# Moving the pool-mix projections of m = 4–7 (first half) out of attention, with pooling as steps in the second gate phase

A Trainium2 kernel in Tile, reviewed for correctness before it was run.

## The reference

~~~python
import math
import jax, jax.numpy as jnp
from jax import lax
import numpy as np
D_MODEL = 1024
BATCH = 1
SEQ = 2048
DEPTH = 1
N_Q_HEADS = 16
N_KV_HEADS = 2
HEAD_DIM = 64
Q_GROUP = N_Q_HEADS // N_KV_HEADS
ATTN_WIDTH = N_Q_HEADS * HEAD_DIM
KV_WIDTH = N_KV_HEADS * HEAD_DIM
WINDOW = 128
BLOCK = 128
NEG_INF = -1e30
NUM_BUCKETS = 32
MAX_DISTANCE = 128
POOL_WINDOWS = (2, 4, 8, 16)
N_POOL_GROUPS = 4
POOL_WIDTH = D_MODEL
POOL_GROUP_WIDTH = POOL_WIDTH // N_POOL_GROUPS
DEEPNORM_ALPHA = (2 * DEPTH) ** 0.25
DEEPNORM_BETA = (8 * DEPTH) ** -0.25
LN_EPS = 1e-5
SPLITS = (ATTN_WIDTH, KV_WIDTH, KV_WIDTH, ATTN_WIDTH, POOL_WIDTH, POOL_WIDTH, D_MODEL, D_MODEL)
IN_WIDTH = sum(SPLITS)
kernel_name = "hybrid_swa_sink_pool_deepnorm_adaln"
def layer_norm(x, gain, bias):
    xf = x.astype(jnp.float32)
    mu = jnp.mean(xf, axis=-1, keepdims=True)
    var = jnp.mean(jnp.square(xf - mu), axis=-1, keepdims=True)
    y = (xf - mu) * lax.rsqrt(var + LN_EPS)
    return (y * gain.astype(jnp.float32) + bias.astype(jnp.float32)).astype(x.dtype)
def t5_causal_bucket(dist):
    max_exact = NUM_BUCKETS // 2
    is_small = dist < max_exact
    d = jnp.maximum(dist, 1).astype(jnp.float32)
    large = max_exact + (jnp.log(d / max_exact) / math.log(MAX_DISTANCE / max_exact)
                         * (NUM_BUCKETS - max_exact)).astype(jnp.int32)
    large = jnp.minimum(large, NUM_BUCKETS - 1)
    return jnp.where(is_small, dist, large)
def band_structure(n_blocks, rel_bias):
    q_loc = jnp.arange(BLOCK)[:, None]
    k_loc = jnp.arange(2 * BLOCK)[None, :]
    dist = q_loc + BLOCK - k_loc
    in_window = (dist >= 0) & (dist < WINDOW)
    key_exists = (jnp.arange(n_blocks)[:, None, None] > 0) | (k_loc[None] >= BLOCK)
    mask = in_window[None] & key_exists
    bucket = t5_causal_bucket(jnp.maximum(dist, 0))
    bias = rel_bias.astype(jnp.float32)[bucket]
    bias = jnp.transpose(bias, (2, 0, 1)).reshape(N_KV_HEADS, Q_GROUP, BLOCK, 2 * BLOCK)
    return mask, bias
def sliding_window_sink_attention(q, k, v, sinks, bias, mask):
    B, S, _ = q.shape
    nb = S // BLOCK
    qb = q.reshape(B, nb, BLOCK, N_KV_HEADS, Q_GROUP, HEAD_DIM)
    def band(t):
        t = t.reshape(B, S, N_KV_HEADS, HEAD_DIM)
        t = jnp.pad(t, ((0, 0), (BLOCK, 0), (0, 0), (0, 0)))
        t = t.reshape(B, nb + 1, BLOCK, N_KV_HEADS, HEAD_DIM)
        return jnp.concatenate([t[:, :-1], t[:, 1:]], axis=2)
    kb, vb = band(k), band(v)
    logits = jnp.einsum('bnqhgd,bnkhd->bnhgqk', qb, kb).astype(jnp.float32) * (HEAD_DIM ** -0.5) + bias
    logits = jnp.where(mask[None, :, None, None], logits, NEG_INF)
    sink = jnp.broadcast_to(sinks.astype(jnp.float32).reshape(N_KV_HEADS, Q_GROUP, 1, 1),
                            logits.shape[:-1] + (1,))
    probs = jax.nn.softmax(jnp.concatenate([logits, sink], axis=-1), axis=-1)[..., :-1]
    out = jnp.einsum('bnhgqk,bnkhd->bnqhgd', probs.astype(v.dtype), vb)
    return out.reshape(B, S, ATTN_WIDTH)
def multiscale_causal_pool(u):
    B, S, _ = u.shape
    ug = u.reshape(B, S, N_POOL_GROUPS, POOL_GROUP_WIDTH).astype(jnp.float32)
    cs = jnp.concatenate([jnp.zeros((B, 1, N_POOL_GROUPS, POOL_GROUP_WIDTH), jnp.float32),
                          jnp.cumsum(ug, axis=1)], axis=1)
    outs = []
    for gi, w in enumerate(POOL_WINDOWS):
        csg = cs[:, :, gi]
        lo = jnp.pad(csg, ((0, 0), (w - 1, 0), (0, 0)))[:, :S]
        count = jnp.minimum(jnp.arange(1, S + 1), w).astype(jnp.float32)[None, :, None]
        outs.append((csg[:, 1:] - lo) / count - ug[:, :, gi])
    return jnp.stack(outs, axis=2).astype(u.dtype)
def setup_inputs(seed: int = 0) -> dict:
    key = jax.random.key(seed)
    ks = jax.random.split(key, 16)
    f32 = jnp.float32
    n = lambda k, shape: jax.random.normal(k, shape, f32)
    return {
        "x": n(ks[0], (BATCH, SEQ, D_MODEL)),
        "c": n(ks[1], (BATCH, D_MODEL)),
        "rel_bias": 0.5 * n(ks[2], (NUM_BUCKETS, N_Q_HEADS)),
        "w_ada": 0.1 * D_MODEL ** -0.5 * n(ks[3], (DEPTH, D_MODEL, 3 * D_MODEL)),
        "b_ada": 0.01 * n(ks[4], (DEPTH, 3 * D_MODEL)),
        "w_in": D_MODEL ** -0.5 * n(ks[5], (DEPTH, D_MODEL, IN_WIDTH)),
        "sinks": n(ks[6], (DEPTH, N_Q_HEADS)),
        "w_pool_mix": POOL_GROUP_WIDTH ** -0.5 * n(ks[7], (DEPTH, N_POOL_GROUPS, POOL_GROUP_WIDTH, POOL_GROUP_WIDTH)),
        "pool_scale": 1.0 + 0.1 * n(ks[8], (DEPTH, POOL_WIDTH)),
        "w_attn_proj": DEEPNORM_BETA * ATTN_WIDTH ** -0.5 * n(ks[9], (DEPTH, ATTN_WIDTH, D_MODEL)),
        "w_pool_proj": DEEPNORM_BETA * POOL_WIDTH ** -0.5 * n(ks[10], (DEPTH, POOL_WIDTH, D_MODEL)),
        "w_out": DEEPNORM_BETA * D_MODEL ** -0.5 * n(ks[11], (DEPTH, D_MODEL, D_MODEL)),
        "ln_gain": 1.0 + 0.02 * n(ks[12], (DEPTH, D_MODEL)),
        "ln_bias": 0.02 * n(ks[13], (DEPTH, D_MODEL)),
    }
def reference(x, c, rel_bias, w_ada, b_ada, w_in, sinks, w_pool_mix, pool_scale,
              w_attn_proj, w_pool_proj, w_out, ln_gain, ln_bias):
    B, S, _ = x.shape
    mask, bias = band_structure(S // BLOCK, rel_bias)
    offsets = [int(o) for o in np.cumsum(SPLITS)[:-1]]
    for l in range(DEPTH):
        mod = jax.nn.silu(c) @ w_ada[l] + b_ada[l]
        shift, scale, gate = jnp.split(mod, 3, axis=-1)
        u = x * (1.0 + scale[:, None, :]) + shift[:, None, :]
        h = u @ w_in[l]
        q, k, v, a_gate, p_in, p_gate, m_a, m_p = jnp.split(h, offsets, axis=-1)
        a = sliding_window_sink_attention(q, k, v, sinks[l], bias, mask) * jax.nn.silu(a_gate)
        a = a @ w_attn_proj[l]
        p = jnp.einsum('bsgc,gcd->bsgd', multiscale_causal_pool(p_in), w_pool_mix[l]).reshape(B, S, POOL_WIDTH)
        p = (p * pool_scale[l]) * jax.nn.silu(p_gate)
        p = p @ w_pool_proj[l]
        y = jax.nn.sigmoid(m_a) * a + jax.nn.sigmoid(m_p) * p
        y = (y @ w_out[l]) * (1.0 + gate[:, None, :])
        x = layer_norm(DEEPNORM_ALPHA * x + y, ln_gain[l], ln_bias[l])
    return x
_drawn_inputs = setup_inputs
def setup_inputs(seed=0):
    import zlib
    import numpy as np
    out = dict(_drawn_inputs(seed))
    spreads = {}
    factors = {'c': 4.439,
     'rel_bias': 8.0,
     'w_ada': 4.447,
     'b_ada': 8.0,
     'sinks': 8.0,
     'pool_scale': 7.063,
     'w_attn_proj': 3.191,
     'ln_gain': 2.89,
     'ln_bias': 2.747}
    for name, (base, spread) in spreads.items():
        noise = np.random.default_rng([zlib.crc32(name.encode()), seed]).standard_normal(out[name].shape)
        drawn = base * np.exp(spread * noise) if base else spread * noise
        out[name] = __import__('jax').numpy.asarray(drawn.astype(out[name].dtype))
    for name, factor in factors.items():
        out[name] = (out[name] * factor).astype(out[name].dtype)
    return out
~~~

## The kernel before

This version passed the check below.

Parts that the change does not touch are left out, as marked.

~~~python
import math
from contextlib import ExitStack
from itertools import cycle
import numpy as np
import concourse.bass as bass
import concourse.tile as tile
from concourse import mybir
from concourse.masks import make_identity
from concourse._compat import with_exitstack
F32 = mybir.dt.float32
F32R = mybir.dt.float32r
AF = mybir.ActivationFunctionType
ALU = mybir.AluOpType
PSUM = bass.MemoryType.PSUM
DRAM = bass.MemoryType.DRAM
P = 128
D = 1024
S = 2048
KT = D // P
CH = 512
NCH = S // CH
NB = CH // P
HEADS = 16
HD = 64
WIN = 128
BUCKETS = 32
MAX_DIST = 128
BIG = 1.0e30
ALPHA = 2.0 ** 0.25
EPS = 1e-5
POOL_W = (2, 4, 8, 16)
ET = 256
WIDE = 64
TQ, TK, TV, TAG, TPG, TMA, TMP = 0, 8, 9, 10, 18, 26, 34
# ... lines 35 to 71 left out
):
    nc = tc.nc
    pe, act, dve, pool, sp = (Ordered(tc, e) for e in (nc.tensor, nc.scalar, nc.vector, nc.gpsimd, nc.sync))
    dp = ctx.enter_context(tc.tile_pool(name="dp", bufs=1, space=DRAM))
    cp = ctx.enter_context(tc.tile_pool(name="cp", bufs=1))
    ps = ctx.enter_context(tc.tile_pool(name="ps", bufs=1, space=PSUM))
    wp = ctx.enter_context(tc.tile_pool(name="wp", bufs=1))
    def set_tile(pl, n):
        return pl.tile([P, 4, 2, CH], F32R, tag=f"set_{n}", name=f"set_{n}")
    sets = {n: set_tile(cp, n) for n in ("B11", "T1", "B21")}
    ident = cp.tile([P, P], F32, name="ident")
    mod = cp.tile([P, 24], F32, name="mod")
    nsink = cp.tile([P, HEADS], F32, name="nsink")
    psc = cp.tile([P, KT], F32, name="psc")
    carry = cp.tile([P, KT, 16], F32, name="carry")
    fix = cp.tile([P, 4, 16], F32, name="fix")
    mhalf = cp.tile([P, 1], F32, name="mhalf")
    warm = cp.tile([P, 1], F32, name="warm")
    own = cp.tile([P, 2, P], mybir.dt.int8, name="own")
    mask = cp.tile([P, P], F32, name="mask")
    wmix_d = dp.tile([KT, P, KT, P], F32, name="wmix_d")
    k_d = dp.tile([2, P, 2, P + 2 * CH], F32, name="k_d")
    v_d = dp.tile([2, P, 2 * NB, P], F32, name="v_d")
    k_end_d = dp.tile([P, 2, P], F32, name="k_end_d")
    v_end_d = dp.tile([P, P], F32, name="v_end_d")
    v_last_d = dp.tile([P, P], F32, name="v_last_d")
    dv_d = dp.tile([2, P, 2 * NB, P], F32, name="dv_d")
    e_d = dp.tile([HEADS, ET], F32, name="e_d")
    e_rep = dp.tile([P, HEADS, ET], F32, name="e_rep")
    gate_d = dp.tile([KT, P], F32, name="gate_d")
    set_names = ("B11", "T1", "T2", "B21", "T3", "B22", "T4", "B12")
    KEPT = ("T1", "T2", "T3", "B22")
    def set_store(name):
        return {n: dp.tile([2, P, 2, CH], F32, name=f"{name}_{n}") for n in set_names}
    u1_d = set_store("u1")
    wo_d = set_store("wo")
    ain_d = [set_store(f"ain{s}") for s in range(2)]
    pin_d = [set_store(f"pin{s}") for s in range(2)]
    gates_d = {n: dp.tile([2, KT, 2, P, CH], F32, name=f"{n}_d") for n in ("ag", "pg", "ma", "mp")}
    y_d = dp.tile([2, KT, 2, P, CH], F32, name="y_d")
    def cols(t, n):
        return t[:, n * CH : (n + 1) * CH]
    def as32(ap):
        return ap.bitcast(F32)
    def low(engine, dst, src, hi):
        engine.tensor_tensor(dst, src, as32(hi), ALU.subtract)
    def mm(*args, **kw):
        pe.matmul(*args, **kw)
    def mm3(acc, whi, wlo, uhi, ulo, start, stop, **kw):
        mm(acc, whi, uhi, start=start, stop=False, **kw)
        mm(acc, whi, ulo, start=False, stop=False, **kw)
        mm(acc, wlo, uhi, start=False, stop=stop, **kw)
    def bank(tag="mm"):
        return ps.tile([P, CH], F32, tag=tag, bufs={"mm": 4, "lg": 2, "pt": 1, "pv": 1}[tag], name=tag)
    class Pools:
        def __init__(self, name, **bufs):
            self.name, self.bufs, self.turns = name, bufs, {}
        def __enter__(self):
            self.stack = ExitStack()
            self.t = self.stack.enter_context(tc.tile_pool(name=self.name, bufs=1, reuse_waits="tile"))
# ... lines 132 to 134 left out
        def weights(self):
            return wp.tile([P, 4, CH], F32, tag="W", bufs=2, name="W")
        def last(self, own):
            return (self.t if own else wp).tile([P, CH], F32, tag="A22", bufs=2, name="A22")
        def split(self):
            return wp.tile([P, D], F32R, tag="wset", bufs=4, name="w_set")
        def turn_of(self, ring):
            return next(self.turns[ring]) if ring in self.turns else None
        def spare(self, dt=F32, ring="spare"):
            room = self.turn_of(ring)
            if room is not None:
                return room
            return self.t.tile([P, D], dt, tag="spare", bufs=self.bufs["spare"], name="spare")
        def c(self, name="c", dt=F32, tag="c"):
            return self.t.tile([P, CH], dt, tag=tag, bufs=self.bufs[tag], name=name)
        def p(self, name):
            return self.c(name, tag="p")
    def split_set(name, i, src, n=1, eng=None):
# ... lines 153 to 159 left out
        low(d, lo, src, hi)
    def put(q, store, name, i, src):
        q.dma_start(store[name][i // 2, :, i % 2, :], src)
    def sums_to(ph, store, i, load, work=None, eng=pool):
        b = []
        def x(r, c):
            return b[r][:, c * CH : (c + 1) * CH]
        def fetch():
            b.extend((ph.spare(), ph.spare()))
            b.reverse()
# ... lines 170 to 190 left out
        return sorted(todo, key=lambda t: t[0])
    def load_raw(store, i):
        def load(x, r):
            for c in range(2):
                sp.dma_start(cols(x, c), store[(("B11", "B12"), ("B21", "B22"))[r][c]][i // 2, :, i % 2, :])
        return load
    class Quad:
        def __init__(self, srcs, consume, ahead=None):
            self.srcs, self.consume, self.ahead = srcs, consume, ahead
        def load(self, ph, own, q=nc.sync, e=nc.gpsimd):
# ... lines 201 to 211 left out
            if e is not None:
                self.sum1(e)
        def load_raw(self, ph):
            self.w, self.a22 = ph.weights(), ph.last(False)
            sp.dma_start(self.a22, self.srcs[1][:, CH:])
# ... lines 217 to 219 left out
        def mid(self, e=nc.gpsimd):
            x = self.w
            e.tensor_tensor(x[:, 1, :], x[:, 1, :], x[:, 0, :], ALU.subtract)
            e.tensor_tensor(x[:, 2, :], x[:, 0, :], x[:, 2, :], ALU.subtract)
        def late(self, e=nc.gpsimd):
            x = self.w
            e.tensor_tensor(x[:, 3, :], x[:, 3, :], x[:, 1, :], ALU.subtract)
        def first(self):
            return self.w[:, 0:2]
        def second(self):
            return self.w[:, 1::2]
        def third(self):
# ... lines 232 to 245 left out
    def half_split(ph, raw):
# ... lines 247 to 250 left out
        return hi, lo
    def product(acc, w, name, first=False, i0=0, i1=4):
        t = sets[name]
        hi, lo = w
# ... lines 255 to 387 left out
    now, due = [0], []
    def defer(ticks, f):
        due.append((now[0] + ticks, len(due), f))
    def run_due(every=False):
# ... lines 392 to 395 left out
    def ring(ph, groups, opened, hooks, nxt, after, by_pairs=False):
# ... lines 397 to 417 left out
        return result
    def steps(hooks, groups, start, todo):
        sizes = [5 * len(g) + 2 * len(n) for g, n in zip(groups, groups[1:] + [[]])]
        for offset, f in todo:
# ... lines 422 to 426 left out
    PLAN = (
# ... lines 428 to 430 left out
    SPLIT_AT = (2, 3, 4, 5, 8, 9, 11, 12, 13, 14, 15, 16, 17, 18)
    FETCH_AT = {"B11": -2, "T1": -1, "T2": 3, "B21": 8, "T3": 10, "B22": 12, "T4": 13}
    def set_steps(ph, store):
        todo = []
        def raw(name, half):
            return as32(sets[name][:, 2 * half : 2 * half + 2, 1, :])
        def fetch(name, half):
            sp.dma_start(raw(name, half), store[name][half])
        def split(name, half):
# ... lines 440 to 446 left out
    def planned(hooks, ph, store, last, pending={}, groups=()):
        if last:
            pending["steps"] = set_steps(ph, store)
        for p, f in pending["steps"]:
            if (p < 14) == last:
                at = (-1, p) if last else (0, p - 14)
                if p < 0:
                    at = (-2, 14 + p) if len(groups) > 1 else (-1, 0)
                hooks.setdefault(at, []).append(f)
        return hooks
    def kv_quad(s):
        vts = []
        def consume(ph, mi, t, src):
            if mi == 0:
                if t == 0:
                    place_kv(ph)
# ... lines 463 to 466 left out
            else:
                vt = ph.c("vt")
                nc.scalar.copy(vt, src)
                vts.append((t, vt))
        def turn(ph, i):
            turn_v(ph, s, *sorted(vts, key=lambda v: v[0])[i])
        return Quad((win[TK], win[TV]), consume), turn
    qs = {}
    def take_q(m, t, src, a=nc.scalar, d=nc.vector):
        x = qs[m, t] = qs_tile(m % 2, t)
        for h in range(2):
            r = h * HD
            a.activation(x[r : r + HD, h, :], src[r : r + HD, :], AF.Copy, scale=-0.125)
        for h in range(2):
            r, o = h * HD, (1 - h) * HD
            d.scalar_tensor_tensor(
                x[o : o + HD, h, :], src[r : r + HD, :], -0.125, as32(x[r : r + HD, h, :]), ALU.mult, ALU.subtract
            )
    def q_quad(m):
        return Quad((win[TQ + m], win[TQ + m + 1]), lambda ph, mi, t, src: take_q(m + mi, t, src))
    def mix_quad(m):
        return Quad((mix_row(m), mix_row(m + 1)), None)
    def mix_row(m):
        return wmix_d[m].rearrange("p k d -> p (k d)")
    def gate_quad(s, name, base, m, kind):
        def consume(ph, mi, t, src):
            g = ph.c("sig")
            if kind:
                nc.scalar.activation(g, src, AF.Silu)
                if kind == "scaled":
                    nc.vector.tensor_scalar(g, g, psc[:, m + mi : m + mi + 1], None, ALU.mult)
            else:
                nc.scalar.copy(g, src)
            defer(2, lambda: sp.dma_start(gates_d[name][s, m + mi, t], g))
        return Quad((win[base + m], win[base + m + 1]), consume)
    def wide(ph, i):
        return ph.t.tile([P, D], F32, tag=f"wide{i}", bufs=1, name=f"wide{i}")
    def gates_ahead(name, s, m, raw):
        g = {}
        def ahead(ph, turn):
            for mi, t in (((0, 0), (1, 1)), ((0, 1), (1, 0)))[turn]:
                x = g[mi, t] = ph.c("g")
                sp.dma_start(x, gates_d[name][s, m + mi, t])
                if raw:
                    wait = {(0, 0): 2, (1, 1): 3, (0, 1): 2, (1, 0): 4}[mi, t]
                    defer(wait, lambda x=x: nc.scalar.activation(x, x, AF.Sigmoid))
        return g, ahead
    unused = []
    def use_up(left=0):
        while len(unused) > left:
            unused.pop(0)()
    def two_behind(use):
        def consume(ph, mi, t, src):
            use_up(1)
            unused.append(lambda: use(ph, mi, t, src))
        return consume
    def attn_quad(s, m):
        g, ahead = gates_ahead("ma", s, m, True)
        def consume(ph, mi, t, src):
            k = m + mi
            if k not in ta:
# ... lines 528 to 530 left out
    def pool_quad(s, m):
        gates, ahead = gates_ahead("mp", s, m, True)
        def consume(ph, mi, t, src):
            g = gates.pop((mi, t))
            dve.tensor_tensor(g, src, g, ALU.mult)
# ... lines 536 to 544 left out
    def norm_row(ph, row, z):
        def small(name):
            return ph.t.tile([P, 1], F32, tag=name, bufs=2, name=name)
        total, mean, down, rs = (small(x) for x in ("total", "mean", "down", "rs"))
        def sums():
            act.activation(z, z, AF.Copy, accum_out=total)
        def squares():
# ... lines 552 to 589 left out
    def out_quad(k):
        def consume(ph, mi, n, src):
            row = k + mi
            z, n_done = zs[row]
# ... lines 594 to 635 left out
    def take_dv(t):
        nonlocal dv
        if t == 0:
            dv = kvp.tile([P, 2 * NB, P], F32R, tag="dv", name="dv")
        return dv
    def take_k(ph, s, t, kp):
        c0 = P + t * CH
        for kv in range(2):
            rows = slice(kv * HD, kv * HD + HD)
            dst = kvp.tile([P, 2, CH], F32R, tag="dv", name="k1") if kv else kk[:, :, c0 : c0 + CH]
            for half in (kv, 1 - kv):
                to = slice(half * HD, half * HD + HD)
                nc.scalar.copy(dst[to, 0, :], kp[rows, :])
                low(nc.vector, dst[to, 1, :], kp[rows, :], dst[rows, 0, :])
            if kv:
                sp.dma_start(k_d[s, :, :, c0 : c0 + CH], as32(dst))
            elif s == 0 and t == 1:
                sp.dma_start(k_end_d, as32(dst[:, :, CH - P :]))
    def load_kv(s):
        if s:
            sp.dma_start(as32(kk[:, :, 0:P]), k_end_d)
            sp.dma_start(as32(vv[:, 0]), v_end_d)
    def bias_rows():
        room = cp.tile([P, 4 * D], F32, tag="set_T2", name="head_T2")
# ... lines 660 to 662 left out
        for b in range(BUCKETS):
            ds = np.nonzero(bk == b)[0]
            if len(ds) == 0:
                continue
            lo_t, hi_t = 127 - int(ds[-1]), 127 - int(ds[0])
            n = hi_t - lo_t + 1
            assert n == len(ds)
            pool.tensor_scalar(
                et[:, lo_t : hi_t + 1], rel[:, b : b + 1].to_broadcast([HEADS, n]), -1.0, None, ALU.mult
            )
        pool.tensor_copy(et[:, P:], et[:, 0:P])
        pool.dma_start(e_d, et)
    def spread_bias(j):
        act.dma_start(e_rep[:, 2 * j : 2 * j + 2, :], e_d[2 * j : 2 * j + 2, :].partition_broadcast(P))
    def attention(ph, s, fills, post, opened):
        tp = ph.t
        run_due(True)
        quads = [q for _, _, q in fills] + post
        K = len(fills)
        def ld(name, src, bufs):
            x = tp.tile([P, CH], F32, tag=name, bufs=bufs, name=name)
            sp.dma_start(x, src)
            return x
        def bias_tile(j):
            bt = tp.tile([P, 2, P], F32, tag="bt", bufs=2, name="bt")
            e_src = e_rep[:, 2 * j : 2 * j + 2, :]
            sp.dma_start(bt, bass.AP(e_src.tensor, e_src.offset + P - 1, [[HEADS * ET - 1, P], [ET, 2], [1, P]]))
            return bt
        now_n, coming = [0], []
        def later(n, f):
            coming.append((max(n, now_n[0]), len(coming), f))
        def run_coming(every=False):
            ready = sorted((x for x in coming if every or x[0] <= now_n[0]), key=lambda x: x[:2])
            for x in ready:
                coming.remove(x)
            for x in ready:
                x[2]()
        def pool_sums(m, t, acc):
            g = m // 2
            w = POOL_W[g]
            vb = tp.tile([P, 16 + CH], F32, tag="vb", bufs=2, name="vb")
            act.copy(vb[:, 16:], acc)
            act.copy(vb[:, 0:16], carry[:, m, :])
            act.copy(carry[:, m, :], acc[:, CH - 16 :])
            cur, k, c0 = vb, 1, 16
            while k < w:
                last = 2 * k == w
                lo_t = 16 - (w - 2 * k)
                if last:
                    nx = tp.tile([P, CH], F32, tag="fin", bufs=2, name="fin")
                    dst = nx
                else:
                    nx = tp.tile([P, 16 + CH], F32, tag=f"nxt{k % 3}", bufs=1, name="nxt")
                    dst = nx[:, lo_t:]
                pool.tensor_tensor(dst, cur[:, lo_t:], cur[:, lo_t - k : 16 + CH - k], ALU.add)
                cur, k = nx, 2 * k
            if s == 0 and t == 0:
                pool.tensor_tensor(cur[:, 0:16], cur[:, 0:16], fix[:, g, :], ALU.mult)
# ... lines 721 to 724 left out
        def take_p(m, t, acc):
            n = max(now_n[0], pool_free[1] + 1, pool_free[0] + 3)
            pool_free[:] = pool_free[1], n
            wait = 1 if POOL_W[m // 2] < 8 else 2
            own = (m % 2, t) == (0, 1)
            x = []
            def first():
                x.append(ld("pg", gates_d["pg"][s, m, t], 2))
                x.extend(pool_sums(m, t, acc))
            def second():
                pg, p, copied = x
                dve.scalar_tensor_tensor(
                    p, p, 1.0 / POOL_W[m // 2], copied if own else acc, ALU.mult, ALU.subtract
                )
                pool.tensor_tensor(p, p, pg, ALU.mult)
                later(n + wait + 1, lambda: keep_raw(pin_d[s], m, t, p))
            later(n + wait, second)
            if own:
                free_b[0] = n
            if n == now_n[0]:
                first()
            else:
                later(n, first)
        def take_gate(name, m, t, src, kept):
            x = src
            if not kept:
                x = tp.tile([P, CH], F32, tag="raw", bufs=1, name="raw")
                act.copy(x, src)
            later(now_n[0], lambda: sp.dma_start(gates_d[name][s, m, t], x))
        def take(x, mi, t, src, kept=False):
            kind, m, _ = fills[x]
            if kind == "mix":
                take_p(m + mi, t, src)
            elif kind == "q":
                n = 8 * (m - 2 + mi) + NB * t + NB - 1
                if kept and n > now_n[0]:
                    later(n, lambda: take_q(m + mi, t, src, act, dve))
                else:
                    take_q(m + mi, t, src, act, dve)
            else:
                take_gate(kind, m + mi, t, src, kept)
        seq = []
        for x in range(K):
            seq += [(x, "T2"), (x, "B21"), (x, "T3"), (x, "B22"), (x + 1, "B11"), (x, "T4"), (x + 1, "T1")]
        seq += [(K + 1, "B11"), (K + 1, "T1")]
        splits = {}
        for i in range(len(seq)):
            lead = 2 if seq[i] == (K + 1, "B11") else 3
            splits.setdefault(i - lead, []).append(i)
        made, st = {}, {0: [*opened[0][:2], None, None]}
        on_dve = set()
        for x, (kind, m, _) in enumerate(fills):
            if kind == "mix" and POOL_W[m // 2] >= 8:
                on_dve |= {(x, "T3"), (x, "T4"), (x + 1, "T2"), (x + 1, "T3")}
        stores = {}
        def split(i):
            x, name = seq[i]
            q = quads[x]
            again = s == 1 and 0 < x < K
            if name == "B11" and x > 1 and not again:
                q.sum1(pool)
            w = ph.split()
            hi, lo = made[i] = w[:, 0:CH], w[:, CH:]
            if 0 < x < K and name in KEPT:
                if again:
                    sp.dma_start(as32(w), kept[x, name])
                    return
                d = kept[x, name] = dp.tile([P, D], F32, name=f"kept_{x}_{name}")
                stores[max(i - 1, 0)] = lambda: sp.dma_start(d, as32(w))
            act.copy(hi, q.block(name))
            low(dve if name == "T1" or (x, name) in on_dve else pool, lo, q.block(name), hi)
            if name == "T1":
                q.mid(pool)
            elif name == "B21" and not again:
                q.late(pool)
        def begun(i):
            x, name = seq[i]
            if i in stores:
                stores.pop(i)()
            if name == "T1":
                st[x][1] = bank()
                if x < K:
                    later(free_b[0], lambda: seed(x))
                    if free_b[0] < now_n[0]:
                        run_coming()
            if name == "B11":
                st[x] = [bank(), None, None, None]
                if x < K and (s == 0 or x + 1 >= K):
                    quads[x + 1].load(ph, False, sp, None)
                elif x < K:
                    quads[x + 1].load_raw(ph)
            if (x, name) == (K - 1, "B22"):
                quads[K + 1].load(ph, False, sp, None)
            for j in splits.get(i, ()):
                split(j)
        def seed(x):
            st[x][2] = bank()
            act.copy(st[x][2], st[x][0])
        def ended(i):
            x, name = seq[i]
            if x >= K or name == "B11":
                return
            a, b, c, p5 = st[x]
            if name == "T1":
                p5 = st[x][3] = tp.tile([P, CH], F32, tag="p5", bufs=2, name="p5")
                act.copy(p5, b)
            elif name == "B21":
                take(x, 0, 0, a)
            elif name == "B22":
                take(x, 0, 1, b)
            elif name == "T4":
                take(x, 1, 0, c)
                take(x, 1, 1, p5, True)
        closing = []
        def close():
            while closing:
                x, name = closing.pop()
                _, b, c, p5 = st[x]
                dve.tensor_tensor(b if name == "T2" else p5, c, p5, ALU.add)
        def filling():
            for i, (x, name) in enumerate(seq):
                begun(i)
                if name in ("T3", "T4"):
                    close()
                w = made.pop(i)
                acc = st[x][{"B11": 0, "B21": 0, "T1": 1, "B22": 1}.get(name, 2)]
                for k in range(4):
                    product(acc, w, name, name in ("B11", "T1"), k, k + 1)
# ... lines 853 to 872 left out
        def turn_mms(L):
            pt = ps.tile([P, 2, P], F32, tag="pt", bufs=1, name="pt")
# ... lines 875 to 883 left out
        def copy_part(pv):
            o2 = tp.tile([HD, 2, P], F32, tag="o2", bufs=1, name="o2")
# ... lines 886 to 890 left out
        N = KT * 2 * NB
        U = 2 * NB
# ... lines 893 to 899 left out
        p5 = st[0][3] = tp.tile([P, CH], F32, tag="p5", bufs=2, name="p5")
# ... lines 901 to 906 left out
        def rooms():
            ph.turns["spare"] = iter([kvp.tile([P, D], F32, tag=f"qs0{t}", name=f"room{t}") for t in range(2)])
# ... lines 909 to 913 left out
        for n in range(N + 3):
# ... lines 915 to 928 left out
            if n - 3 in pvs:
                pv = pvs.pop(n - 3)
                jj, tt, bb = (n - 3) // U, (n - 3) // NB % 2, (n - 3) % NB
                if bb == 0:
                    outs[jj, tt] = tp.tile([P, CH], F32, tag="o", bufs=2, name="o")
# ... lines 934 to 940 left out
            if pt is not None:
                px = tp.tile([P, 2, 2, P], F32R, tag="pth", bufs=1, name="px")
# ... lines 943 to 945 left out
            if n < N:
                lg, c0 = lgs.pop(n)
                L = tp.tile([P, 2, P + 4], F32, tag="L", bufs=3, name="L")
                nm = tp.tile([P, 2], F32, tag="nm", bufs=4, name="nm")
                sm = tp.tile([P, 2], F32, tag="sm", bufs=4, name="sm")
# ... lines 951 to 974 left out
            if pt is not None:
                low(dve, px[:, 1], pt, px[:, 0])
                pm = None
                if not k0:
                    pm = tp.tile([P, 2, 2, P], F32R, tag="ptl", bufs=1, name="pm")
# ... lines 980 to 1033 left out
    def fold_parts(ph, g):
        m, r, w = [], [], []
        def fetch(half):
            if half == 0:
                r.append(ph.c("mr"))
# ... lines 1039 to 1041 left out
        def split(half):
            if half == 0:
                for n in ("mhi", "mlo"):
                    m.append(ph.t.tile([P, CH], F32R, tag="mix", bufs=2, name=n))
# ... lines 1046 to 1051 left out
        def fold(half):
            mhi, mlo = m
            hi, lo = w
            for i in range(0, 4, 2):
                acc = bank("pt" if i else "pv").rearrange("p (e c) -> p e c", e=2)
                accs.append((4 * half + i, acc))
                for e in range(2):
                    for ct in range(2):
                        a0 = ct * CH + (i + e) * P
                        cols = slice(ct * 256, (ct + 1) * 256)
                        mm3(acc[:, e], hi[:, a0 : a0 + P], lo[:, a0 : a0 + P], mhi[:, cols], mlo[:, cols], ct == 0, ct == 1)
        def keep():
            for k, acc in accs:
                st = ph.c("st").rearrange("p (m e d) -> p m e d", m=2, e=2)
# ... lines 1066 to 1069 left out
        return (
            (0, lambda: fetch(0)),
            (1, lambda: fetch(1)),
            (2, lambda: split(0)),
            (4, lambda: fold(0)),
            (5, lambda: (keep(), split(1))),
            (7, lambda: fold(1)),
            (8, keep),
        )
    def modulate(u, k):
        act.activation(u, u, AF.Identity, bias=mod[:, k : k + 1], scale=mod[:, KT + k : KT + k + 1])
    def gate_quads(s):
        kv, turn = kv_quad(s)
        g = {}
        for name, base, kind in (("ag", TAG, "silu"), ("pg", TPG, "scaled"), ("ma", TMA, "raw"), ("mp", TMP, "raw")):
            for m in range(0, KT, 2):
                g[name, m] = gate_quad(s, name, base, m, "" if (name, m) in (("mp", 4), ("mp", 6)) else kind)
        def row(name, *ms):
            return [g[name, m] for m in ms]
        ring_groups = [row("ag", 0, 2), row("ag", 4, 6), row("pg", 0, 2), [kv, q_quad(0)], row("pg", 4, 6)]
        x = {n: [mk(m) for m in range(0, KT, 2)] for n, mk in (("mix", mix_quad), ("q", q_quad))}
        ma, mp = row("ma", 0, 2, 4, 6), row("mp", 0, 2)
        fills = [
            ("mix", 0, x["mix"][0]), ("ma", 0, ma[0]), ("q", 2, x["q"][1]), ("mix", 2, x["mix"][1]),
            ("ma", 2, ma[1]), ("q", 4, x["q"][2]), ("mix", 4, x["mix"][2]), ("ma", 4, ma[2]), ("mp", 0, mp[0]),
            ("q", 6, x["q"][3]), ("mix", 6, x["mix"][3]), ("ma", 6, ma[3]), ("mp", 2, mp[1]),
        ]
        return ring_groups, fills, row("mp", 4, 6), turn
    def gate_modulation(ph, m, cb):
        wa = []
        def fetch():
            wa.append(ph.spare(ring="gate"))
            sp.dma_start(wa[0], wada[m])
        def work():
            dve.tensor_tensor_reduce(
                wa[0], wa[0], cb, 1.0, mod[:, m : m + 1], ALU.mult, ALU.add, mod[:, m : m + 1]
            )
        return (0, fetch), (3, work)
    def head(ph, plan0):
        ct = ph.t.tile([P, KT], F32, tag="ct", bufs=1, name="ct")
        sg = ph.t.tile([P, KT], F32, tag="sg", bufs=1, name="sg")
        cb = ph.t.tile([P, D], F32, tag="cb", bufs=1, name="cb")
        kq, kk_room, vv_room = rooms_of("head")
        early = [cp.tile([P, 4 * D], F32, tag=f"set_{n}", name=f"head_{n}") for n in ("B22", "T3", "T4")]
        places = [t[:, i * D : (i + 1) * D] for t in early for i in range(4)] + kq
        ws = [places[2 * k : 2 * k + 2] for k in (6, 1, 2, 3, 4, 5, 0, 7)]
        late = [cols2(kk_room, n) for n in range(2)]
        sp.dma_start(ct, ccol)
        sp.dma_start(cb, c.partition_broadcast(P))
# ... lines 1119 to 1124 left out
        act.activation(cb, cb, AF.Silu)
        dve.tensor_scalar(mod[:, KT:], mod[:, KT:], 1.0, None, ALU.add)
        xs, ts, sums, starts = {}, {}, {}, []
        def load(k):
            for w, m in zip(ws[k], (k, KT + k)):
                sp.dma_start(w, (wadat if m < KT else wada)[m])
            if k in (0, 1, 6, 7):
                t = ph.spare() if k < 2 else late[k - 6]
                xs[k] = cols(t, 0), cols(t, 1)
                sp.dma_start(t, xt[0, k])
# ... lines 1135 to 1308 left out
        return opened, cb, [rest_b22, rest_t4]
    def turned(hooks, turn, gi):
        for i in range(2):
            hooks.setdefault((gi, 1 + 2 * i), []).append(lambda i=i: turn(i))
    def first_phase(ph, plan0, opened, cb, rest):
# ... lines 1314 to 1322 left out
        for i in range(4):
# ... lines 1324 to 1330 left out
            )
            steps(hooks, groups, (5, 18, 31, 47)[i], todo)
        for i in range(8):
            steps(hooks, groups, 6 + 4 * i, gate_modulation(ph, 2 * KT + i, cb))
        at(3, 0, lambda: ph.turns.clear())
        at(0, 4, lambda: groups[0][1].late(dve))
        for n, f in zip((4, 6), rest):
            at(0, n, f)
        opened_by = [q for _, _, q in fills[:2]]
        return ring(ph, groups, opened, hooks, opened_by, lambda tick: [front(ph, opened_by[0], tick)])
    def second_phase(ph, opened, post, plan1):
        groups, fills, _, turn = plan1
        cb = ph.t.tile([P, D], F32, tag="cb", bufs=1, name="cb")
        hooks = {}
# ... lines 1345 to 1347 left out
        def load_wo(x, k):
            for n in range(2):
                sp.dma_start(cols(x, n), wout[k, n])
        side = []
        for raw, i in ((ain_d[0], 3), *((pin_d[0], i) for i in range(4))):
            side.append(sums_to(ph, raw, i, load_raw(raw, i)))
        for i in range(4):
            ks = (i, 4 + i)
            side.append(sums_to(
                ph,
                wo_d,
                i,
                lambda x, r, ks=ks: load_wo(x, ks[r]),
                lambda x, r: dve.tensor_tensor(x, x, cb, ALU.mult),
            ))
        ahead, hooks = hooks, {}
        for start, todo in zip((14, 18, 22, 26, 30, 33, 36, 43, 48), side):
            for offset, f in todo:
                at = int(start + offset) - 14
                hooks.setdefault((at // 14, at % 14), []).append(f)
        later_hooks, hooks = hooks, ahead
        hooks.setdefault((0, 2), []).append(gate_rows)
        planned(hooks, ph, u1_d, True)
        opened = ring(ph, [post], opened, hooks, groups[0], lambda tick: [front(ph, q, tick) for q in groups[0]])
        hooks = later_hooks
        planned(hooks, ph, None, False)
        hooks.setdefault((2, 0), []).append(lambda: ph.turns.clear())
        turned(hooks, lambda i: turn(ph, i), 4)
        opened_by = [q for _, _, q in fills[:2]]
        return ring(ph, groups, opened, hooks, opened_by, lambda tick: [front(ph, opened_by[0], tick)])
    def pairs(make):
        return [[make(m), make(m + 2)] for m in (0, 4)]
    rooms = {}
    kept = {}
    kk = vv = dv = None
    def rooms_of(name, dt=F32):
        q = [kvp.tile([P, D], dt, tag=f"qs{i // 2}{i % 2}", name=f"{name}_qs{i}") for i in range(4)]
        k = kvp.tile([P, 2 * (P + 2 * CH)], F32, tag="kk", name=f"{name}_kk")
        v = kvp.tile([P, (2 * NB + 1) * P], F32, tag="vv", name=f"{name}_vv")
        return q, k, v
    def place_kv(ph):
        nonlocal kk, vv
        ph.turns.clear()
        kk = kvp.tile([P, 2, P + 2 * CH], F32R, tag="kk", name="kk")
        vv = kvp.tile([P, 2 * NB + 1, P], F32R, tag="vv", name="vv")
    def qs_tile(mi, t):
        return kvp.tile([P, 2, CH], F32R, tag=f"qs{mi}{t}", name=f"qs{mi}{t}")
# ... lines 1395 to 1397 left out
    kvp = kv_stack.enter_context(tc.tile_pool(name="kvp", bufs=1))
    def late_sets(pl, *names):
        for n in names:
            sets[n] = set_tile(pl, n)
    plans = [gate_quads(s) for s in range(2)]
    with Pools("g0", spare=2, p=2, c=5) as ph:
        started = head(ph, plans[0])
        kq, k, v = rooms_of("first", F32R)
        rooms["fold"] = kq[:2]
        ph.turns["fold"] = cycle([cols2(k, n) for n in range(2)])
        ph.turns["gate"] = cycle([cols2(v, 0)])
        ph.turns["spare"] = cycle([None, None, *(as32(x) for x in kq[2:])])
        opened = first_phase(ph, plans[0], *started)
    with Pools("a0") as ph:
        opened = attention(ph, 0, plans[0][1], plans[0][2], opened)
    with Pools("g1", spare=4, p=2, c=5) as ph:
        kq, k, v = rooms_of("second")
        ph.turns["spare"] = cycle([cols2(k, 0), cols2(k, 1), None, None, *kq])
        opened = second_phase(ph, opened, plans[0][2], plans[1])
    with Pools("a1") as ph:
        opened = attention(ph, 1, plans[1][1], plans[1][2], opened)
    kv_stack.close()
    ta, vec = {}, {}
    with Pools("mix", spare=4, p=2, c=8) as ph:
        for k in range(4, KT):
            ta[k] = wide(ph, k)
        phases = [([plans[1][2]], None)]
        for s in range(2):
            phases.append((pairs(lambda m, s=s: attn_quad(s, m)), ain_d[s]))
            phases.append((pairs(lambda m, s=s: pool_quad(s, m)), pin_d[s]))
        outs = [out_quad(k) for k in range(0, S // P, 2)]
        phases.append(([outs[i : i + 2] for i in range(0, 8, 2)], wo_d))
        every = [(i, gi) for i, (groups, _) in enumerate(phases) for gi in range(len(groups))]
        sides = [{} for _ in phases]
        for n, (raw, i) in enumerate([(ain_d[1], 3), *((pin_d[1], i) for i in range(4))]):
            for offset, f in sums_to(ph, raw, i, load_raw(raw, i)):
                at = int(11 + 14 * n + offset)
                i, gi = every[at // 14]
                sides[i].setdefault((gi, at % 14), []).append(f)
        for i, (groups, store) in enumerate(phases):
            hooks = sides[i]
            if i:
# ... lines 1440 to 1445 left out
            else:
                def vectors():
                    for name, src in (("gain", gain), ("lnb", lnb)):
                        vec[name] = wide(ph, len(vec))
                        sp.dma_start(vec[name], src.partition_broadcast(P))
                hooks.setdefault((0, 3), []).append(vectors)
                for at, row in ((1, 2), (1, 3), (5, 4), (5, 5)):
                    hooks.setdefault((0, at), []).append(lambda row=row: load_z(ph, row))
# ... lines 1454 to 1458 left out
_INS = ['xt', 'xr', 'c', 'ccol', 'relT', 'wadat', 'wada', 'bada', 'win', 'wpt', 'sinks', 'mix', 'pscale', 'wap', 'wpp', 'wout', 'gain', 'lnb']
_OUT = (S, D)
def kernel(**inputs):
# ... lines 1462 to 1493 left out
    for name in _INS:
        v = np.ascontiguousarray(laid[name])
        arrays[f"in_{name}_dram"] = v
        args.append(nc.dram_tensor(f"in_{name}_dram", v.shape, mybir.dt.from_np(v.dtype), kind="ExternalInput").ap())
    args.append(nc.dram_tensor("out_0_dram", _OUT, F32, kind="ExternalOutput").ap())
# ... lines 1499 to 1503 left out
~~~

## The change

In the first half of the sequence, the pool-mix quads for m = 4 and 6 leave the attention fill stream, and the cheaper `mp` gate quads for m = 4 and 6 take their places. The displaced mix products run as the `post` quads of the second phase. They are stored raw in `wide_d`, then window-summed, gated and written to `pin_d[0]` by `pool_steps`, using the idle `vv` and `dv` rooms. Split weights kept from the first attention are now keyed by kind and m, because the two halves no longer run the same fills. The side sums for `pin_d` and `wo_d` are reordered so that rows 2 and 3 of `pin_d` come later.

~~~diff
--- before.py
+++ after.py
@@ -107,8 +107,9 @@
     wo_d = set_store("wo")
     ain_d = [set_store(f"ain{s}") for s in range(2)]
     pin_d = [set_store(f"pin{s}") for s in range(2)]
     gates_d = {n: dp.tile([2, KT, 2, P, CH], F32, name=f"{n}_d") for n in ("ag", "pg", "ma", "mp")}
+    wide_d = dp.tile([KT, 2, P, CH], F32, name="wide_d")
     y_d = dp.tile([2, KT, 2, P, CH], F32, name="y_d")
     def cols(t, n):
         return t[:, n * CH : (n + 1) * CH]
     def as32(ap):
@@ -485,8 +486,50 @@
     def q_quad(m):
         return Quad((win[TQ + m], win[TQ + m + 1]), lambda ph, mi, t, src: take_q(m + mi, t, src))
     def mix_quad(m):
         return Quad((mix_row(m), mix_row(m + 1)), None)
+    def raw_mix_quad(m):
+        def consume(ph, mi, t, src):
+            x = ph.c("sig")
+            nc.scalar.copy(x, src)
+            if t:
+                nc.scalar.copy(carry[:, m + mi, :], x[:, CH - 16 :])
+            defer(2, lambda: sp.dma_start(wide_d[m + mi, t], x))
+        return Quad((mix_row(m), mix_row(m + 1)), consume)
+    def pool_steps(ph, rooms, m, t):
+        g = m // 2
+        w = POOL_W[g]
+        first, second = rooms
+        vb = first[:, 0 : 16 + CH]
+        places = (second[:, 0 : 16 + CH], first[:, 16 + CH : 2 * (16 + CH)])
+        x = []
+        def fetch():
+            sp.dma_start(vb[:, 16:], wide_d[m, t])
+            if t:
+                sp.dma_start(vb[:, 0:16], wide_d[m, 0, :, CH - 16 :])
+            else:
+                pool.memset(vb[:, 0:16], 0.0)
+            x.append(ph.c("pgate"))
+            sp.dma_start(x[0], gates_d["pg"][0, m, t])
+        def sums():
+            cur, k = vb, 1
+            while k < w:
+                to = places[0]
+                places[:] = places[::-1]
+                a = 16 - (w - 2 * k)
+                pool.tensor_tensor(to[:, a:], cur[:, a:], cur[:, a - k : 16 + CH - k], ALU.add)
+                cur, k = to, 2 * k
+            if t == 0:
+                pool.tensor_tensor(cur[:, 16:32], cur[:, 16:32], fix[:, g, :], ALU.mult)
+            x.append(cur[:, 16:])
+        def gated():
+            p = x[1]
+            dve.scalar_tensor_tensor(p, p, 1.0 / w, vb[:, 16:], ALU.mult, ALU.subtract)
+            pool.tensor_tensor(p, p, x[0], ALU.mult)
+        def keep():
+            put(sp, pin_d[0], (("B11", "B12"), ("B21", "B22"))[m % 2][t], m // 2, x[1])
+        places = list(places)
+        return [(0, fetch), (2, sums), (3.5, gated), (5, keep)]
     def mix_row(m):
         return wmix_d[m].rearrange("p k d -> p (k d)")
     def gate_quad(s, name, base, m, kind):
         def consume(ph, mi, t, src):
@@ -678,8 +721,9 @@
         tp = ph.t
         run_due(True)
         quads = [q for _, _, q in fills] + post
         K = len(fills)
+        wanted = {f[:2] for f in plans[1][1]}
         def ld(name, src, bufs):
             x = tp.tile([P, CH], F32, tag=name, bufs=bufs, name=name)
             sp.dma_start(x, src)
             return x
@@ -779,18 +823,18 @@
         stores = {}
         def split(i):
             x, name = seq[i]
             q = quads[x]
-            again = s == 1 and 0 < x < K
+            again = 0 < x < K and s == 1 and fills[x][:2] in kept
             if name == "B11" and x > 1 and not again:
                 q.sum1(pool)
             w = ph.split()
             hi, lo = made[i] = w[:, 0:CH], w[:, CH:]
-            if 0 < x < K and name in KEPT:
-                if again:
-                    sp.dma_start(as32(w), kept[x, name])
-                    return
-                d = kept[x, name] = dp.tile([P, D], F32, name=f"kept_{x}_{name}")
+            if again and name in KEPT:
+                sp.dma_start(as32(w), kept[fills[x][:2]][name])
+                return
+            if 0 < x < K and s == 0 and name in KEPT and fills[x][:2] in wanted:
+                d = kept.setdefault(fills[x][:2], {})[name] = dp.tile([P, D], F32, name=f"kept_{x}_{name}")
                 stores[max(i - 1, 0)] = lambda: sp.dma_start(d, as32(w))
             act.copy(hi, q.block(name))
             low(dve if name == "T1" or (x, name) in on_dve else pool, lo, q.block(name), hi)
             if name == "T1":
@@ -808,12 +852,12 @@
                     if free_b[0] < now_n[0]:
                         run_coming()
             if name == "B11":
                 st[x] = [bank(), None, None, None]
-                if x < K and (s == 0 or x + 1 >= K):
+                if x + 1 < K and s and fills[x + 1][:2] in kept:
+                    quads[x + 1].load_raw(ph)
+                elif x < K:
                     quads[x + 1].load(ph, False, sp, None)
-                elif x < K:
-                    quads[x + 1].load_raw(ph)
             if (x, name) == (K - 1, "B22"):
                 quads[K + 1].load(ph, False, sp, None)
             for j in splits.get(i, ()):
                 split(j)
@@ -1093,9 +1137,12 @@
             ("mix", 0, x["mix"][0]), ("ma", 0, ma[0]), ("q", 2, x["q"][1]), ("mix", 2, x["mix"][1]),
             ("ma", 2, ma[1]), ("q", 4, x["q"][2]), ("mix", 4, x["mix"][2]), ("ma", 4, ma[2]), ("mp", 0, mp[0]),
             ("q", 6, x["q"][3]), ("mix", 6, x["mix"][3]), ("ma", 6, ma[3]), ("mp", 2, mp[1]),
         ]
-        return ring_groups, fills, row("mp", 4, 6), turn
+        if s:
+            return ring_groups, fills, row("mp", 4, 6), turn
+        late = {("mix", m): ("mp", m, g["mp", m]) for m in (4, 6)}
+        return ring_groups, [late.get(f[:2], f) for f in fills], [raw_mix_quad(m) for m in (4, 6)], turn
     def gate_modulation(ph, m, cb):
         wa = []
         def fetch():
             wa.append(ph.spare(ring="gate"))
@@ -1360,9 +1407,17 @@
                 lambda x, r, ks=ks: load_wo(x, ks[r]),
                 lambda x, r: dve.tensor_tensor(x, x, cb, ALU.mult),
             ))
         ahead, hooks = hooks, {}
-        for start, todo in zip((14, 18, 22, 26, 30, 33, 36, 43, 48), side):
+        rooms_v = ph.turns.pop("pooling")
+        for n, (m, t) in enumerate((m, t) for m in range(4, KT) for t in range(2)):
+            for offset, f in pool_steps(ph, rooms_v, m, t):
+                at = int(9 + 5 * n + offset)
+                if at < 14:
+                    ahead.setdefault((0, at), []).append(f)
+                else:
+                    hooks.setdefault(((at - 14) // 14, at % 14), []).append(f)
+        for start, todo in zip((14, 18, 22, 36, 48, 26, 30, 33, 43), side):
             for offset, f in todo:
                 at = int(start + offset) - 14
                 hooks.setdefault((at // 14, at % 14), []).append(f)
         later_hooks, hooks = hooks, ahead
@@ -1412,8 +1467,9 @@
         opened = attention(ph, 0, plans[0][1], plans[0][2], opened)
     with Pools("g1", spare=4, p=2, c=5) as ph:
         kq, k, v = rooms_of("second")
         ph.turns["spare"] = cycle([cols2(k, 0), cols2(k, 1), None, None, *kq])
+        ph.turns["pooling"] = v, kvp.tile([P, D], F32, tag="dv", name="second_dv")
         opened = second_phase(ph, opened, plans[0][2], plans[1])
     with Pools("a1") as ph:
         opened = attention(ph, 1, plans[1][1], plans[1][2], opened)
     kv_stack.close()
~~~

## The check

The check is the build for the chip, then a run in the instruction-level simulator with its race detector on. The run must end, and the outputs must be finite and agree with the reference within bounds. The ways it can end:

A. it passes
B. a data race: two accesses to the same memory (SBUF, PSUM or DRAM) that nothing orders, a PSUM bank conflict among them
C. a semaphore race: a wait that different increments can meet, or an increment or clear that is not ordered with a wait and can change what the wait sees
D. deadlock or hang: instructions wait on each other for ever, whether the build finds the cycle, the simulator stops, or the run times out
E. NaN or inf turns up in an output or on the way
F. wrong values: finite, but they differ from the reference by more than the check allows
G. a read of memory that was never written or still holds another tile's data, or an access out of bounds
H. the build refuses the kernel: no space, an operand or instruction that the hardware rules do not allow, or a check of the builder such as low-precision accumulation
I. the chip stops the program with an error

## The review, before the run

**Least trusted: side sums of `pin_d[0]`, row 3, against the last `keep`.**
- Pool steps run at `int(9 + 5 * n + offset)` with offsets 0, 2, 3.5 and 5. The eight (m, t) pairs store at ticks 14, 19, 24, 29, 34, 39, 44 and 49.
- The last pair, (7, 1), is fetched at 44, summed at 46, gated at 47 and kept at 49. Its `put` fills `B22` at row 7 // 2 = 3.
- The starts `(14, 18, 22, 36, 48, 26, 30, 33, 43)` zip with ain row 3, pin rows 0–3, then wo rows 0–3. Pin row 2 starts at 36, after its last keep at 29. Pin row 3 starts at 48.
- Both loops subtract 14 and index the same hook table. Pin row 3 begins at hook (2, 6); the last keep is at hook (2, 7).
- `load_raw(raw, 3)` reads all four blocks of row 3, `B22` included. If `fetch` in `sums_to` is at offset 0 and loads both rows, that DMA is traced before the write exists.
- Tile orders what it sees: the later write waits for the read. The read then gets never-written DRAM, which the simulator holds as NaN. The row-3 sums and the pool projection would be built on that read.
- It is safe only if row 1 loads at offset 1 or more. At equal ticks the keep comes first, since pool steps are appended first. Those lines are not shown, but `fetch` takes both spares at once, which suggests both loads are there.

**`wide_d` store before fetch.** `raw_mix_quad` defers its store by two ticks.
- `FETCH_AT` refills set B21 at tick 8, so the first quad's B21 should end by about tick 6. Its store falls by about 8, before the fetch at 9.
- B22 is refilled at 12, so (4, 1) is stored by about 13 and fetched at 14.
- (5, 0) is fetched at 19. Tight, but plausible.

**Rooms.** `first` is `vv`, 9 × 128 = 1152 columns, and 2 × 528 = 1056 are used. `second` is 1024 wide and 528 are used. `place_kv` and `k1` take these tags in group 3, tick 56 onward, after the last use at 49. Safe.

**Window sums.**
- For w = 8 the starts are 10, 12, 16; for w = 16 they are 2, 4, 8, 16. Each read stays within columns the previous step wrote.
- The two places alternate and `vb` survives for the subtraction.
- History is memset for t = 0 and reloaded from `wide_d[m, 0]` for t = 1. `fix` applies only at t = 0, on columns 16:32. Safe.

**`carry`.** Only t = 1 writes it, with the last 16 columns, before the second attention reads it. Safe.

**`c` slots.** There are five. One `pgate` lives about three ticks. With one product per tick, about three `sig` tiles await their deferred DMA. The count fits.

**`p` slots.** There are two. The order wo at 33, then raw pin at 36 is new. A slot deadlock is possible but unlikely.

**Spare ring.** Fetch times are the same set as before, so each room recurs at the same ticks. Safe.

**`kept`.**
- `wanted` excludes mp 4 and mp 6, so neither is saved. In the second half mix 4 and mix 6 are not in `kept`, so they get a full `load`, `sum1`, `mid` and `late`.
- `x + 1 < K` and `0 < x < K` guard the index into `fills`. Safe.

**Gates.** mp 4 and 6 now go through `take_gate` and are stored raw, as the old post quads stored them. `pg` for m = 4–7 was written in the first phase. Safe.

**`wo` earlier.** `cb` is filled in the post ring, before tick 26. Safe.

**Numerics.** All fp32, with the same formula as the old `second()`. No new rounding concern.

Chances: A 33, B 1, C 1, D 4, E 36, F 4, G 20, H 1, I 0.

Forecast: E.

## The result

The version produced NaN or inf.

~~~text
NonfiniteError: pin0_B22_126 has 65536 nan elements, 100%
~~~

## The repair

A later version passed the same check. Against the failing version:

~~~diff
--- before.py
+++ after.py
@@ -1410,19 +1410,19 @@
         ahead, hooks = hooks, {}
         rooms_v = ph.turns.pop("pooling")
         for n, (m, t) in enumerate((m, t) for m in range(4, KT) for t in range(2)):
             for offset, f in pool_steps(ph, rooms_v, m, t):
                 at = int(9 + 5 * n + offset)
                 if at < 14:
                     ahead.setdefault((0, at), []).append(f)
                 else:
                     hooks.setdefault(((at - 14) // 14, at % 14), []).append(f)
-        for start, todo in zip((14, 18, 22, 36, 48, 26, 30, 33, 43), side):
+        for start, todo in zip((14, 18, 22, 36, 50, 26, 30, 33, 43), side):
             for offset, f in todo:
                 at = int(start + offset) - 14
                 hooks.setdefault((at // 14, at % 14), []).append(f)
         later_hooks, hooks = hooks, ahead
         hooks.setdefault((0, 2), []).append(gate_rows)
         planned(hooks, ph, u1_d, True)
         opened = ring(ph, [post], opened, hooks, groups[0], lambda tick: [front(ph, q, tick) for q in groups[0]])
         hooks = later_hooks
         planned(hooks, ph, None, False)
~~~

## Why

**The fault.** The load of row 3 of `pin_d[0]` is scheduled one tick before the store of the last block of that row.

**The store.** `pool_steps` ends with `put(sp, pin_d[0], (("B11", "B12"), ("B21", "B22"))[m % 2][t], m // 2, x[1])` at offset 5, and its steps are placed by `at = int(9 + 5 * n + offset)`. The pairs (m, t) run from (4, 0) to (7, 1), so the last has n = 7.
- It is fetched at 44, summed at 46, gated at 47 and kept at 49.
- With m % 2 = 1 and t = 1 the block is `B22`; m // 2 = 3 gives row 3.
- 49 − 14 = 35, which is hook (2, 7).

**The load.** `side` holds ain row 3, then pin rows 0 to 3, then four `wo` rows. The fifth start, 48, therefore belongs to pin row 3, and 48 − 14 = 34 is hook (2, 6). `load_raw` reads `store["B22"][1, :, 1, :]`, the very block stored at 49. The other three blocks of row 3 are kept at 34, 39 and 44, so only `B22` is late. Row 2's last keep is at 29 and its sums start at 36, so row 2 is sound.

**How the message comes about.** Tile derives its dependencies from the order in which instructions are traced. A load traced before the store gives no read-after-write wait; the store is merely made to follow the load. Nothing else in the code shown fills that block earlier. Before the change `pin_d[0]` was filled during the first attention, so any start in the second phase was late enough.

The load therefore finds DRAM never written, which the simulator holds as NaN. The count fits: one `[P, CH]` block is 128 × 512 = 65536 elements, all NaN. The whole `B22` tile has 262144 elements and a `set_steps` fetch of half of it has 131072, so the message matches one block as `load_raw` reads it.

**The repair.** It changes one number, 48 to 50. The load of pin row 3 moves to hook (2, 8), after the keep at (2, 7). The store is now traced first, and Tile makes the load wait for it. This cures the fault, since the load now reads the data that was meant. The other starts, the pool steps and the window sums are the same in the version that passed, so none of them had to change. The order is still held only by hand-set tick numbers: a change to 9, 5 or the offsets could bring the fault back.

**What stays open.** The offsets inside `sums_to` are in lines left out. The failure and the repair together indicate that the `B22` load was traced before the keep, most simply in `fetch` at offset 0, tick 48. Whether a start of 49 would do is not run. The keep is appended to that hook first, so it should, if hooks run in list order.

## On a chip

The fault would do harm on a chip too: the load would take whatever that DRAM held before, and the row-3 sums and the pool projection of the first half would be built on it, with nothing certain to report it. This rests on the order of store and load in the code; that the stale bytes show up as NaN is the simulator's doing, and nothing shown tells what a chip's DRAM would hold.

## The review in hindsight

The review was right in place, mechanism and letter. The deciding step was to compute both ends in the same hook table: "Pin row 3 begins at hook (2, 6); the last keep is at hook (2, 7)." It then used the fact that Tile orders only what it has already traced, so that a load traced too early reads never-written DRAM. The message named the `B22` store of `pin_d[0]` and the size of one block; it does not give the row, which the repair confirms.

It also stated the one condition that would have saved the change, a load at offset 1 or later, and leaned against it because `fetch` takes both spares at once. Those lines are left out, which may explain why E, at 36, stood barely above A, at 33.

One small flaw is in the wording: "It is safe only if row 1 loads at offset 1 or more" means the index `r` = 1 of `load_raw`, the `B21`/`B22` pair, though "row" stands for rows of `pin_d` in the same paragraph.

## What to carry to other kernels

When a producer is moved to a later phase, list every consumer placed by hand-set ticks and compute the last store and the first load on one scale, block by block. Automatic dependency tracking orders a load after a store only if the store was traced first; in the opposite order the load silently takes the old content. Check the last trip of the producer in particular: here seven of the eight moved blocks were in time, and one was late by a single tick.
